# A change to a kernel

A Trainium2 kernel in raw Bass. Each change is traced through the code before it is run; then its result is given, and at the end why.

## The inputs

From the reference program:

~~~python
D_MODEL = 1024
BATCH = 1
SEQ = 1024
DEPTH = 1
HEAD_DIM = 64
BLOCK = 128
NEG_INF = -1e30
A_HEADS = 8
A_KV_HEADS = 2
A_WINDOW = 128
B_HEADS = 8
B_PATTERNS = ((128, 1), (512, 4), (2048, 16))
C_HEADS = 8
IDX_HEADS = 4
IDX_DIM = 64
TOPK_MAX = 256
D_HEADS = 8
N_BRANCH = 4
BRANCH_WIDTH = 8 * HEAD_DIM
N_ALIBI_HEADS = A_HEADS + B_HEADS + C_HEADS
D_FF = 2816
CONV_WIDTH = 3
LN_EPS = 1e-5
DEEPNORM_ALPHA = (2 * DEPTH) ** 0.25
DEEPNORM_BETA = (8 * DEPTH) ** -0.25
IN_SPLIT_SIZES = (
    A_HEADS * HEAD_DIM, A_KV_HEADS * HEAD_DIM, A_KV_HEADS * HEAD_DIM,
    B_HEADS * HEAD_DIM, B_HEADS * HEAD_DIM, B_HEADS * HEAD_DIM,
    C_HEADS * HEAD_DIM, HEAD_DIM, HEAD_DIM, IDX_HEADS * IDX_DIM, IDX_DIM, IDX_HEADS,
    D_HEADS * HEAD_DIM, D_HEADS * HEAD_DIM, D_HEADS * HEAD_DIM, D_HEADS,
)
IN_WIDTH = sum(IN_SPLIT_SIZES)
kernel_name = "hybrid_gated_parallel_mixer_deepnorm"
_drawn_inputs = setup_inputs
def setup_inputs(seed: int = 0) -> dict:
    key = jax.random.key(seed)
    ks = jax.random.split(key, 17)
    nrm = lambda k, shape, scale: jax.random.normal(k, shape, jnp.float32) * scale
    return {
        "x": nrm(ks[0], (BATCH, SEQ, D_MODEL), 1.0),
        "w_in": nrm(ks[1], (DEPTH, D_MODEL, IN_WIDTH), D_MODEL ** -0.5),
        "b_forget": jnp.linspace(1.0, 6.0, D_HEADS, dtype=jnp.float32)[None] + nrm(ks[2], (DEPTH, D_HEADS), 0.1),
        "sinks": nrm(ks[3], (DEPTH, A_HEADS), 0.5),
        "w_branch": nrm(ks[4], (DEPTH, N_BRANCH, BRANCH_WIDTH, D_MODEL), BRANCH_WIDTH ** -0.5),
        "w_gate": nrm(ks[5], (DEPTH, D_MODEL, N_BRANCH * D_MODEL), D_MODEL ** -0.5),
        "b_gate": nrm(ks[6], (DEPTH, N_BRANCH * D_MODEL), 0.1),
        "w_out": nrm(ks[7], (DEPTH, D_MODEL, D_MODEL), DEEPNORM_BETA * D_MODEL ** -0.5),
        "ln1_g": 1.0 + nrm(ks[8], (DEPTH, D_MODEL), 0.02),
        "ln1_b": nrm(ks[9], (DEPTH, D_MODEL), 0.02),
        "w_up": nrm(ks[10], (DEPTH, D_MODEL, D_FF), D_MODEL ** -0.5),
        "w_ffn_gate": nrm(ks[11], (DEPTH, D_MODEL, D_FF), D_MODEL ** -0.5),
        "conv_w": nrm(ks[12], (DEPTH, CONV_WIDTH, D_FF), CONV_WIDTH ** -0.5),
        "conv_b": nrm(ks[13], (DEPTH, D_FF), 0.02),
        "w_down": nrm(ks[14], (DEPTH, D_FF, D_MODEL), DEEPNORM_BETA * D_FF ** -0.5),
        "ln2_g": 1.0 + nrm(ks[15], (DEPTH, D_MODEL), 0.02),
        "ln2_b": nrm(ks[16], (DEPTH, D_MODEL), 0.02),
    }
def setup_inputs(seed=0):
    import zlib
    import numpy as np
    out = dict(_drawn_inputs(seed))
    spreads = {}
    factors = {'sinks': 6.62,
     'b_gate': 7.101,
     'ln1_g': 2.854,
     'ln1_b': 2.708,
     'conv_b': 8.0,
     'ln2_g': 2.863,
     'ln2_b': 2.858}
    for name, (base, spread) in spreads.items():
        noise = np.random.default_rng([zlib.crc32(name.encode()), seed]).standard_normal(out[name].shape)
        drawn = base * np.exp(spread * noise) if base else spread * noise
        out[name] = jnp.asarray(drawn.astype(out[name].dtype))
    for name, factor in factors.items():
        out[name] = (out[name] * factor).astype(out[name].dtype)
    return out
~~~

## The kernel

This version passes the check below. Parts that the changes do not touch are left out, as marked.

~~~python
import itertools
import math
from contextlib import ExitStack
import numpy as np
import concourse.bass as bass
from concourse import mybir
F32 = mybir.dt.float32
F32R = mybir.dt.float32r
BF16 = mybir.dt.bfloat16
U32 = mybir.dt.uint32
U8 = mybir.dt.uint8
ALU = mybir.AluOpType
ACT = mybir.ActivationFunctionType
P = 128
D_MODEL = 1024
SEQ = 1024
NTOK = SEQ // P
NKT = D_MODEL // P
HALF = 512
HD = 64
# ... lines 21 to 23 left out
TOPK = 256
# ... lines 25 to 32 left out
A, B, C, D = range(4)
# ... lines 34 to 43 left out
F_ROWS = slice(96, P)
F_AT = P - HEADS
DIST0 = SEQ - P
FIRST_TOPK = TOPK // P
SC_OFF = {}
SC_COLS = 0
for _i in range(FIRST_TOPK, NTOK):
    SC_OFF[_i] = SC_COLS
    SC_COLS += (_i + 1) * P
NSC = NTOK - FIRST_TOPK
IDX_UNITS = [(i, h) for i in range(FIRST_TOPK, NTOK) for h in range(IDX_HEADS)]
IDX_BANKS = [[n % 2] if (i + 1) * P <= 512 else [0, 1] for n, (i, h) in enumerate(IDX_UNITS)]
RELUS = list(itertools.accumulate(len(banks) for banks in IDX_BANKS))
# ... lines 57 to 68 stand in the diff
POOL_SUMS = 3
SPILLED = (2, 3, 4, 7)
PAIRS = HEADS // 2
O_TILES = BRANCH_WIDTH // P
O_SPLITS = O_TILES * len(BRANCH_ORDER)
# ... lines 74 to 115 left out
    return br in (B, D) or (br, pr) == (A, 0)
# ... lines 117 to 153 left out
BESIDE_LAST = {B: ((0, 2), (2, 0), (2, 1), (3, 1), (5, 2), (8, 1), (11, 0), (13, 1), (14, 0), (15, 1),
                   (18, 1), (20, 1)),
               A: ((0, 0), (0, 0), (0, 2), (1, 2), (2, 0), (2, 2), (3, 2), (4, 0), (5, 0), (5, 2),
# ... lines 157 to 163 stand in the diff
             (6, 2), (7, 0), (7, 1), (7, 2), (8, 1), (8, 1), (8, 1), (8, 2), (8, 2), (9, 2),
             (11, 0), (11, 1), (12, 0), (12, 2), (13, 2), (17, 2), (19, 2), (20, 1), (21, 1),
# ... lines 166 to 170 left out
            ((0, 2), (0, 2), (1, 2), (3, 0), (3, 1), (3, 1), (5, 2), (6, 2), (8, 2), (9, 2),
             (9, 2), (11, 0), (11, 0), (11, 1), (13, 0), (13, 2), (15, 0), (16, 2), (17, 1),
# ... lines 173 to 179 stand in the diff
GATE_TILES = [(br, dt) for br in BRANCH_ORDER for dt in STORED_GATES[br] if (br, dt) not in FILLER_GATES] + HEAD_TILES
NGATE = len(GATE_TILES) // 2
assert len(GATE_TILES) == 2 * NGATE
def placed(br, pr, g):
    if br == C:
        gates = tuple((c, "gate", h) for h, c in enumerate((0, 6))) if pr else ()
# ... lines 186 to 195 left out
    if br in (B, D):
# ... lines 197 to 202 left out
    for nb, br in enumerate(BRANCH_ORDER):
# ... lines 204 to 248 left out
def build_layer(nc, x, w_in, b_forget, sinks, w_branch, w_gate, b_gate, w_out, ln1_g, ln1_b,
# ... lines 250 to 256 left out
    with ctx:
# ... lines 258 to 261 left out
        mid = sb("mid", [P, NKT, SEQ])
# ... lines 263 to 273 left out
        heads = sb("heads", [P, 8, SEQ], F32R, mixer)
        o_t = sb("o_t", [P, 4, SEQ], F32, mixer)
        score = sb("score", [P, SC_COLS], F32, mixer)
# ... lines 277 to 281 left out
        bias, dist = aux[:, 0:SEQ], aux[:, SEQ:2 * SEQ]
# ... lines 283 to 288 left out
        forget = sb("forget", [P, 1], F32, mixer)
# ... lines 290 to 337 left out
        heads_dram = nc.dram_tensor("first_heads", [len(HEAD_TILES), P, SEQ], F32, kind="Internal").ap()
# ... lines 339 to 345 left out
        forget_set = sem("forget_set")
# ... lines 347 to 375 left out
        merge_free = sem("merge_free")
# ... lines 377 to 437 left out
        first_placed = sem("first_placed")
        banded_bias = sem("banded_bias")
        split_done = sem("split_done")
        sum_done = sem("sum_done")
        mid_stored = sem("mid_stored")
        mid_loaded = {t: sem(f"mid_loaded{t}") for t in SPILLED}
# ... lines 444 to 448 left out
        junk = o_top[:, :].bitcast(U8).rearrange("p (s x) -> p s x", s=2)
# ... lines 450 to 461 left out
        ring_list = []
# ... lines 463 to 488 left out
        def att_stat(kind, u):
            at = 6 * kind + 2 * (u // 2 % PROB_SLOTS) + u % 2
            return att[:, at:at + 1]
        def att_pair(kind, j):
# ... lines 493 to 499 stand in the diff
        def wo_source(k):
# ... lines 501 to 503 left out
        def ring_sources(step):
            kind = step[0]
            win = w_in[0]
            if kind == "iq":
                return [(w_tile(win, IQ + P * step[1], P), NKT, P, None)]
            if kind == "ik_f_iw":
                return [((w_tile(win, IK, 96), w_tile(win, IN_WIDTH - 32, 32)), NKT, P, None)]
            if kind in ("q", "k", "v"):
                col = {"q": Q_COL, "k": K_COL, "v": V_COL}[kind][step[1]]
                return [(w_tile(win, col + P * step[2], P), NKT, P, None)]
            if kind == "attn" and step[2] < PAIRS - 1:
                br, pr = step[1], step[2] + 1
                gate = [(w_tile(w_gate[0], br * D_MODEL + (gates_of(br) + pr - 1) * P, P), NKT, P, None)] if br == C and pr else []
                return [src for k in (("k", "q", "v") if br in (B, D) else ("q",)) for src in ring_sources((k, br, pr))
                        ] + gate
            if kind == "scores":
                return [(w_tile(w_gate[0], br * D_MODEL + dt * P, P), NKT, P, None) for br, dt in FILLER_GATES]
            if kind == "merge":
                br = step[1]
                res = [(w_tile(w_gate[0], br * D_MODEL, P), NKT, P, None)]
                for i in range(NKT // 2):
                    res.append((w_tile(w_branch[0, br], 2 * i * P, 2 * P, O_TILES), O_TILES, 2 * P, None))
                    if br == FINAL and i >= 2:
                        res += [wo_source(k) for k in (2 * i - 4, 2 * i - 3)]
                return res
            if kind == "outproj":
                return [wo_source(k) for k in range(4, NKT)]
            return []
# ... lines 532 to 534 left out
        for step in STEPS:
# ... lines 536 to 542 left out
        for g, (dram, *_rest) in enumerate(source for step in STEPS for source in ring_sources(step)):
            before = raw_count[g - 2] if g >= 2 else 0
# ... lines 545 to 548 left out
        def sums_of(br):
            return NKT * (BRANCH_ORDER.index(br) - 1)
# ... lines 551 to 609 left out
        def first_head(what):
            return o_t[:, 0 if what == "q" else 1, :]
        def placed_first(br, part):
            return 3 * (BRANCH_ORDER.index(br) - 1) + part
        gate_out = [o_t[:, 2, :], o_t[:, 3, :]]
        merge_places = (pair[0], chunk2, pair[1], obank2)
# ... lines 616 to 622 stand in the diff
                return prob[:, at, :]
            return (bias, dist)[at - 2] if br == FINAL else o_t[:, at - 2, :]
# ... lines 625 to 658 left out
        def _(pe):
            ring, chunks, obanks, pvs = Tally(), Tally(), Tally(), Tally()
# ... lines 661 to 760 left out
            def attention(br, pr, filler, later_filler):
# ... lines 762 to 801 left out
                def fill(parts):
                    for _ in range(parts):
                        next(filler, None)
                def fill_at(g, where):
                    fill(parts[g][where])
                    for _ in range(later[g][where] if later_filler else 0):
# ... lines 808 to 817 stand in the diff
                if beside_v(br, pr):
# ... lines 819 to 822 left out
                    fill(2)
# ... lines 824 to 827 left out
                for g in range(len(stream) + 2):
                    j, c = stream[g] if g < len(stream) else (NGROUPS, 1)
                    fill_at(g, 0)
                    for p, u in asked(br, pr, g):
# ... lines 832 to 835 left out
                        if p == 0 and br != B and u in (4, 8):
                            pe.wait_ge(first_placed, placed_first(br, u // 4 + 1))
# ... lines 838 to 842 left out
                    if g == 2:
                        pe.wait_ge(chunk_free, chunk_base[1])
                        if pr == 0 and merge_tiles.n:
                            pe.wait_ge(merge_free, merge_tiles.n)
# ... lines 847 to 1155 left out
        def _(sp):
            ring = Tally()
            def load_weights(source):
                dram, kt, cols, _k = source
                g = ring.next() - 1
                if g >= 2:
                    sp.wait_ge(lo_ready, g - 1)
                at = 0
                for view in dram if isinstance(dram, tuple) else (dram,):
                    width = view.shape[-1]
                    sp.dma_start(ring_view(w_raw, g, kt, cols)[:, :, at:at + width], view
                                 ).then_inc(raw_loaded[g % 2], 16)
                    at += width
# ... lines 1169 to 1205 left out
            def load_heads(br):
                at = BRANCH_ORDER.index(br) - 1
                if at == 0:
                    sp.wait_ge(merge_free, 4)
                else:
                    sp.wait_ge(sum_done, sums_of(BRANCH_ORDER[at]) + 4)
                for what in ("q", "k"):
                    tile = GATE_TILES.index((what, br))
                    sp.wait_ge(gate_stored[tile % 2], 16 * (tile // 2 + 1))
                    sp.dma_start(first_head(what), tile_kept((what, br))).then_inc(heads_loaded, 16)
            def load_gate_tile(br, dt):
                at = BRANCH_ORDER.index(br)
                if dt == 1 or br == FINAL and dt < 4:
                    sp.wait_ge(obank_full, 16 * (at + 1))
# ... lines 1220 to 1228 stand in the diff
                    tile = GATE_TILES.index((br, dt))
                    sp.wait_ge(gate_stored[tile % 2], 16 * (tile // 2 + 1))
                sp.dma_start(gate_home(br, dt), gates_dram[br, dt]).then_inc(gate_in[gate_place(br, dt)], 16)
            def store_out(t):
                sp.wait_ge(out_ready, t + 1)
                sp.dma_start(out[0, t * P:(t + 1) * P, :], mid[:, t, :]).then_inc(out_stored, 16)
# ... lines 1235 to 1251 left out
            for t in range(4, NTOK):
                sp.dma_start(mid[:, t, :], x[0, t * P:(t + 1) * P, :]).then_inc(x_loaded[t], 16)
                if t == 4:
                    load_weights(ring_sources(STEPS[2])[0])
            def forget_bias(h):
                if h == 0:
                    sp.wait_ge(c_stored, 16)
                sp.wait_ge(bias_used, h + 1)
                sp.dma_start((bias, dist)[h % 2][:, :], c_dram[h].partition_broadcast(P)
                             ).then_inc(c_bias[h % 2], 16)
            for step in STEPS[3:]:
                late = step[0] == "attn" and step[1] == D and 0 < step[2] < PAIRS - 1
                if step[0] == "scores":
# ... lines 1265 to 1278 stand in the diff
                    for k in range(2):
# ... lines 1280 to 1296 left out
                if step == ("attn", B, 0):
                    sp.dma_start(convb[:, :], conv_b[0].rearrange("(c p) -> p c", p=P),
                                 allow_slow_non_contiguous=True).then_inc(late_params, 16)
# ... lines 1300 to 1308 stand in the diff
                    else:
                        forget_bias(2 * step[2] + 1)
                if step[0] == "outproj":
                    for row, t in enumerate(ROWS):
                        sp.wait_ge(split_done, O_SPLITS + row + 1)
                        sp.dma_start(mid[:, row, :], x[0, t * P:(t + 1) * P, :]).then_inc(x_loaded[t], 16)
                    for n in range(2):
                        load_up(n)
                    for row, t in enumerate(ROWS):
# ... lines 1318 to 1322 left out
                        sp.dma_start(x1_dram[t * P:(t + 1) * P, :], mid[:, row, :]).then_inc(x1_stored[row], 16)
# ... lines 1324 to 1374 left out
        def _(act):
            ring, chunks, obanks, pts, vparts = Tally(), Tally(), Tally(), Tally(), Tally()
            tiles, halves, staged_at = (Tally(), Tally()), Tally(), {}
            def split_weights(n=1):
                for _ in range(n):
                    g = ring.next() - 1
                    kt, cols, k_out = ring_list[g]
                    act.wait_ge(raw_loaded[g % 2], raw_count[g])
                    if k_out is not None:
                        if k_out == 4:
                            act.wait_ge(*next(told for told in reversed(tile_released[:g]) if told))
                    elif g >= 2:
                        act.wait_ge(*tile_released[split_order[split_index[g] - 2]])
                    if ring_at["gates",] <= g < ring_at["gates",] + 2:
                        act.wait_ge(gate_product, GATE_ENDS[split_index[g] % 2] + 1)
                    nc.scalar.activation(split_into(0, g), w_raw[:, g % 2, 0:kt * cols],
                                         ACT.Copy).then_inc(hi_ready, 1)
            def ahead():
                if ring.n < len(ring_list):
                    split_weights()
# ... lines 1395 to 1487 left out
            def exps(br, pr, u):
                h, e, i, k0, n = units_of(br, pr)[u]
                act.wait_ge(pair_free[0], tiles[0].next())
                span = slice(0, n)
                if br == A:
                    act.wait_ge(sink_set, 2 * SINKS.index((pr, u // 2)) + u % 2 + 1)
                    span = slice(0, n + 1)
                last = nc.scalar.activation(prob_slot(br, u)[:, span], prob_slot(br, u)[:, span], ACT.Exp,
                                            bias=att_stat(0, u), scale=-1.0, accum_out=att_stat(1, u))
                if u % 2 == 1:
                    last.then_inc(exp_done, 1)
            def q_hi(br, pr, e, src, cols=slice(0, SEQ)):
                part(heads[0:HD, e, cols], src, scale=q_scale(br, 2 * pr + e))
            def k_hi(e, src, rows=(0, 1), cols=slice(0, SEQ)):
                for r in rows:
                    part(heads[r * HD:(r + 1) * HD, 2 + 2 * e, cols], src)
# ... lines 1504 to 1529 left out
            def attention(br, pr):
# ... lines 1531 to 1557 left out
                for g in range(len(stream) + 3):
# ... lines 1559 to 1572 left out
                    if pr == PAIRS - 1 and -2 <= g - len(stream) <= 0:
                        k = g - len(stream) + 2
                        nc.scalar.activation(o_hi[:, k, :], o_t[:, k, :], ACT.Copy).then_inc(o_hi_ready, 1)
            def spill(t):
                act.dma_start(merged_dram[SPILLED.index(t)], mid[:, t, :]).then_inc(mid_stored, 16)
# ... lines 1578 to 1581 left out
            def first_heads(br):
                at = BRANCH_ORDER.index(br)
                act.wait_ge(merge_full, NKT * at)
                act.wait_ge(heads_loaded, 32 * at)
                first_half(br, 0)
            def first_half(br, s):
                q_hi(br, 0, 0, first_head("q")[0:HD, half_cols(s)], half_cols(s))
# ... lines 1589 to 1600 stand in the diff
            for step in STEPS:
                kind = step[0]
                if kind == "x":
                    for n in range(2 * NTOK):
# ... lines 1605 to 1608 left out
                        if n == 13:
                            act.wait_ge(forget_set, 1)
# ... lines 1611 to 1619 left out
                elif kind == "iq":
# ... lines 1621 to 1626 left out
                    if step[1] == 0:
                        act.wait_ge(forget_set, 2)
# ... lines 1629 to 1660 left out
                elif kind == "v_c":
                    for c in range(2):
                        t = chunk_in().rearrange("p (t c) -> p t c", c=P)
                        part(v_view1[:, 4 * c:4 * c + 4, 0:HD], t[:, :, HD:P])
# ... lines 1665 to 1672 stand in the diff
                        tiles[0].next()
                        if unit < 2:
# ... lines 1675 to 1738 left out
                elif kind == "merge":
                    br = step[1]
                    if br == D:
                        for t in SPILLED:
                            act.dma_start(mid[:, t, :], merged_dram[SPILLED.index(t)]).then_inc(mid_loaded[t], 16)
                    def merged_hi(k):
                        if k < POOL_SUMS:
                            act.wait_ge(sum_done, sums_of(FINAL) + k + 1)
# ... lines 1747 to 1749 left out
                    for dt in range(2, NKT):
                        while ring.n <= ring_at[step] + (FINAL_WEIGHTS if br == FINAL else MERGE_WEIGHTS).get(dt, 0):
                            ahead()
                        if br == FINAL:
                            merged_hi(dt - 2)
                            if dt == 5:
                                act.wait_ge(merged, 1)
                                act.dma_start(bias[:, :], ln1_g[0].partition_broadcast(P)).then_inc(ln_loaded, 16)
                                act.dma_start(dist[:, :], ln1_b[0].partition_broadcast(P)).then_inc(ln_loaded, 16)
                            if dt >= gates_of(br):
# ... lines 1760 to 1762 left out
                                part(gate_home(br, dt), early_gates[:, EARLY_GATES[dt], :], ACT.Sigmoid,
                                     bias=gate_bias_of(br, dt))
                        if br == B and dt - 3 in SPILLED:
                            act.wait_ge(merge_free, merge_at(B) + dt - 2)
                            spill(dt - 3)
                    if br == FINAL:
                        while ring.n <= ring_at["outproj",]:
                            ahead()
# ... lines 1771 to 1778 stand in the diff
                                act.wait_ge(merge_free, merge_at(B) + t + 1)
                                spill(t)
                elif kind == "outproj":
                    for _tile in range(2):
                        ahead()
                    def x1_hi(row):
# ... lines 1785 to 1794 left out
                        else:
                            if j == 0:
                                act.wait_ge(lo_ready, len(ring_list))
# ... lines 1798 to 1817 left out
                elif kind == "up":
                    for q in range(2, len(PRODUCTS)):
# ... lines 1820 to 1830 left out
                        elif p == 3:
# ... lines 1832 to 1840 left out
                            nc.scalar.activation(conv_s[:, :], up_s[:, :], ACT.Identity, scale=convw[:, 2, n:n + 1],
                                                 bias=convb[:, n:n + 1]).then_inc(conv_set, 1)
# ... lines 1843 to 1870 left out
        def _(pool):
            ring, sums, own_steps = Tally(), Tally(), Tally()
            def own(ins):
                ins.then_inc(pool_step, 1)
                pool.wait_ge(pool_step, own_steps.next())
            def split_weights(n=1):
                for _ in range(n):
                    g = ring.next() - 1
                    kt, cols, _k = ring_list[g]
                    pool.wait_ge(hi_ready, g + 1)
                    nc.gpsimd.tensor_tensor(split_into(1, g), w_raw[:, g % 2, 0:kt * cols],
                                            split_into(0, g).bitcast(F32),
                                            ALU.subtract).then_inc(lo_ready, 1)
# ... lines 1884 to 1909 left out
            def distances():
# ... lines 1911 to 1917 left out
            def set_sinks(pr, j):
                for u in (2 * j, 2 * j + 1) if pr < PAIRS else ():
                    h, e, i, k0, n = units_of(A, pr)[u]
                    nc.gpsimd.tensor_scalar(prob_slot(A, u)[:, n:n + 1], sink_neg[:, h:h + 1], 1.0, 1.0,
                                            ALU.mult, ALU.mult).then_inc(sink_set, 1)
# ... lines 1923 to 1956 left out
            def make_bias(pr):
                for e in range(2):
                    nc.gpsimd.tensor_scalar(head_bias(A, pr, e), dist_a[:], SLOPES[A][2 * pr + e], 1.0,
                                            ALU.mult, ALU.mult).then_inc(banded_bias, 1)
            needed = 0
            for step in STEPS:
                needed += len(ring_sources(step))
                if step[0] in ("x", "ik_f_iw", "iq", "iw", "scores"):
                    if step[0] == "x":
                        split_weights(2)
                        pool.wait_ge(params_loaded, 32)
                        nc.gpsimd.tensor_scalar(sink_neg[:], sink[:], -1.0, None, ALU.mult).then_inc(consts_ready, 1)
# ... lines 1969 to 1979 left out
                elif step[0] == "merge":
                    br = step[1]
                    for dt in range(NKT if br != FINAL else POOL_SUMS):
                        split_weights(ring_at[step] + 1 + (FINAL_WEIGHTS if br == FINAL else MERGE_WEIGHTS).get(dt, 0) - ring.n)
                        if br == FINAL:
# ... lines 1985 to 1991 stand in the diff
                        normalise(br, 0)
                    if pr == 0:
                        normalise(br, 1)
                    for g in range(len(chunk_stream(br)) + 2):
# ... lines 1996 to 1998 left out
                        if br == A and pr < PAIRS - 1 and g == 4:
                            make_bias(pr + 1)
                        if splits_at(br, pr, g):
# ... lines 2002 to 2015 stand in the diff
                        pool.wait_ge(bias_used, 2 + HEADS)
                        distances().then_inc(dist_ready, 1)
# ... lines 2018 to 2034 left out
        def _(dve):
            chunks, obanks, parts, own_steps = Tally(), Tally(), Tally(), Tally()
            tiles, halves, pts, exps_done, keys = (Tally(), Tally()), Tally(), Tally(), Tally(), Tally()
            def own(ins):
                ins.then_inc(vec_step, 1)
                dve.wait_ge(vec_step, own_steps.next())
# ... lines 2041 to 2054 left out
            def forget_sums():
# ... lines 2056 to 2063 left out
                nc.vector.tensor_tensor_scan(az, ones, z, 0.0, ALU.mult, ALU.add).then_inc(forget_set, 1)
            def topk_search():
                low, cand = (stat[:, 24 + 8 * k:24 + 8 * k + NSC].bitcast(U32) for k in (1, 2))
                count = stat[:, 56:56 + NSC]
# ... lines 2068 to 2087 left out
                for bit in range(30, -1, -1):
                    own(nc.vector.scalar_tensor_tensor(cand, low, 1 << bit, marks[0], ALU.bitwise_or, ALU.bitwise_xor))
                    yield
                    yield from count_at_least(cand.bitcast(F32))
                    hit = marks[1]
# ... lines 2093 to 2098 stand in the diff
                own(nc.vector.tensor_copy(kept[0], marks[0]))
                marks[:] = kept
            def topk_distances():
                limit = stat[:, 40:40 + NSC]
                above = stat[:, 56:56 + NSC]
                need = stat[:, 24:24 + NSC]
                for i in range(FIRST_TOPK, NTOK):
# ... lines 2106 to 2114 stand in the diff
                    yield
                    own(nc.vector.tensor_tensor_scan(rank, equal, equal, 0.0, ALU.add, ALU.bypass))
                    yield
                    left = equal
                    own(nc.vector.scalar_tensor_tensor(left, rank, need[:, b:b + 1], equal, ALU.is_gt, ALU.mult))
# ... lines 2120 to 2126 stand in the diff
            def ln_counts():
                count, tmp, di = mid[:, 0, :], mid[:, 1, :], mid[:, 2, :].bitcast(U32)
                own(nc.vector.tensor_scalar(count, dist[:], 128.0, None, ALU.is_le))
                yield
# ... lines 2131 to 2147 left out
            def biased(br, pr, u):
# ... lines 2149 to 2157 left out
                if br == B:
                    add = head_bias(B, pr, e)[:, DIST0 - i * P:SEQ]
                elif br == A:
                    add = head_bias(A, pr, e)[:, 2 * P - n:2 * P]
                elif br == D:
                    add = head_bias(D, pr, e)[:, 0:n]
                else:
                    scale = SLOPES[C][h]
                    add = dist_a[:, 2 * P - n:2 * P] if i < FIRST_TOPK else score[:, SC_OFF[i]:SC_OFF[i] + n]
                src = pair_in(0)[:, score_at(br, u):SEQ]
                nc.vector.tensor_tensor_reduce(
                    out=prob_slot(br, u)[:, 0:n], in0=src[:, 0:n], in1=add, scale=scale,
                    scalar=sink_neg[:, h:h + 1] if br == A else 3e38, op0=ALU.add, op1=ALU.min,
                    accum_out=att_stat(0, u)).then_inc(pair_free[0], 1)
# ... lines 2172 to 2174 left out
            def inverse(br, j):
                dve.wait_ge(exp_done, exps_done.next())
                nc.vector.reciprocal(att_pair(3, j), att_pair(1, j)).then_inc(rsum_ready, 1)
            def q_lo(br, pr, e, src, cols=slice(0, SEQ)):
                act_wrote()
                return nc.vector.scalar_tensor_tensor(
                    heads[HD:P, e, cols], src, q_scale(br, 2 * pr + e),
                    heads[0:HD, e, cols].bitcast(F32), ALU.mult, ALU.subtract)
            def k_lo(e, src, rows=(0, 1), cols=slice(0, SEQ)):
                for r in rows:
                    last = lo_part(heads[r * HD:(r + 1) * HD, 3 + 2 * e, cols], src,
                                   heads[r * HD:(r + 1) * HD, 2 + 2 * e, cols], len(rows) if r == rows[0] else 0)
                return last
# ... lines 2188 to 2225 left out
            def attention(br, pr):
# ... lines 2227 to 2235 left out
                def outputs(j):
# ... lines 2237 to 2239 left out
                    nc.vector.tensor_tensor(o_t[e * HD:(e + 1) * HD, pr, m // 2 * HALF:(m // 2 + 1) * HALF],
                                            obank[o % 2][HD:P, :], o_top[0:HD, :], ALU.add).then_inc(obank_free, 1)
# ... lines 2242 to 2253 stand in the diff
                waiting, early = (1 if pr == 0 else None), True
                for g in range(len(stream) + 3):
# ... lines 2256 to 2262 left out
                    if waiting is not None and early:
                        inverse(br, waiting)
# ... lines 2265 to 2267 left out
                    if waiting is not None:
                        inverse(br, waiting)
# ... lines 2270 to 2275 left out
                    if br == A and waiting is not None:
                        inverse(br, waiting)
# ... lines 2278 to 2280 left out
                    for what, h in placed(br, pr, g):
                        place(br, pr + 1, what, h)
# ... lines 2283 to 2288 stand in the diff
            def make_bias(pr, e):
                own(nc.vector.scalar_tensor_tensor(head_bias(B, pr, e), dist[:], SLOPES[B][2 * pr + e],
                                                   mid[:, 1, :], ALU.mult, ALU.add))
# ... lines 2292 to 2299 left out
            def o_lo(br, k):
                dve.wait_ge(o_hi_ready, O_TILES * BRANCH_ORDER.index(br) + k + 1)
                lo_part(o_low(br)[:, k, :], o_t[:, k, :], o_hi[:, k, :], 0).then_inc(split_done, 1)
            def ln_partial(t, s, which):
                own(nc.vector.bn_stats(ln_stat(t, which)[:, 8 + 6 * s:14 + 6 * s], mid[:, t, half_cols(s)]))
            def ln_variance(t, which):
                st = ln_stat(t, which)
                own(nc.vector.bn_aggr(st[:, 0:2], st[:, 8:20]))
                nc.vector.tensor_scalar(st[:, 3:4], st[:, 1:2], LN_EPS, None, ALU.add).then_inc(vec_part, 1)
# ... lines 2309 to 2374 left out
            def weight_sums(last):
                while summed.n <= min(last, len(PRODUCTS) - 1):
# ... lines 2377 to 2380 left out
                    up, gate = up_raw[:, n % 2, :], gate_raw[:, n % 2, :]
# ... lines 2382 to 2401 left out
            def topk_parts(parts):
                if obanks.n:
                    dve.wait_ge(obank_free, obanks.n)
                for _ in range(parts):
                    next(topk, None)
                topk_done.next(parts)
# ... lines 2408 to 2413 left out
            def gated(br, dt):
                gate, src = gate_home(br, dt), merge_places[dt % 4]
                if dt == 0:
                    dve.wait_ge(pair_free[1], tiles[1].next())
                elif dt < gates_of(br):
                    at = gate_place(br, dt)
                    dve.wait_ge(gate_in[at], gates_in[at].next(16))
# ... lines 2421 to 2453 stand in the diff
                    dve.wait_ge(consts_ready, 1)
# ... lines 2455 to 2484 left out
                elif kind == "q":
# ... lines 2486 to 2491 left out
                    q_lo(step[1], step[2], 1, src[HD:P, :]).then_inc(pair_free[k], 1)
# ... lines 2493 to 2501 left out
                elif kind == "k":
# ... lines 2503 to 2505 left out
                    src = pair_in(k)
# ... lines 2507 to 2513 stand in the diff
                                       2 * (1 - r))
# ... lines 2515 to 2517 left out
                elif kind in ("iw", "v_c"):
                    for c in range(2):
# ... lines 2520 to 2523 left out
                        else:
# ... lines 2525 to 2536 stand in the diff
                    src = pair_in(1)
                    nc.vector.tensor_copy(stage(step[1]), src[:, :]).then_inc(pair_free[1], 1)
                elif kind == "scores":
                    for i in range(FIRST_TOPK, NTOK):
# ... lines 2541 to 2557 left out
                elif kind == "gates":
                    dve.wait_ge(filler_taken, len(FILLER_GATES))
                    for q, (n, p) in enumerate(GATE_PRODUCTS):
# ... lines 2561 to 2564 left out
                        if p == 6:
# ... lines 2566 to 2568 left out
                            minus(a_right, first, bank, ALU.add).then_inc(gate_combined, 1)
                        elif p == 5:
# ... lines 2571 to 2574 left out
                            minus(b_right, first, bank, ALU.add).then_inc(gate_combined, 1)
                        elif p == 7:
                            dve.wait_ge(gate_combined, 5 * n + COMBINED[5])
                            minus(b_right, b_right, bank, ALU.add).then_inc(gate_combined, 1)
                        elif p == 3:
                            dve.wait_ge(gate_combined, 5 * n + COMBINED[6])
                            minus(a_right, a_right, bank, ALU.add).then_inc(gate_combined, 1)
                        elif p == 4:
                            minus(b_left, first, bank, ALU.add).then_inc(gate_combined, 1)
# ... lines 2584 to 2588 left out
                elif kind == "osplit":
                    for k in range(0 if step[1] == FINAL else 2, O_TILES):
                        o_lo(step[1], k)
                elif kind == "merge":
# ... lines 2593 to 2612 stand in the diff
                        merged_lo(NKT - 1)
                elif kind == "outproj":
                    def token_sums(row):
# ... lines 2616 to 2627 left out
                        nc.vector.scalar_tensor_tensor(
                            token_block(3, 1, j), e2.rearrange("p (k t) -> p k t", k=4), 1.0,
                            token_block(3, 0, j).bitcast(F32), ALU.mult, ALU.subtract).then_inc(b_ready, 1)
# ... lines 2631 to 2776 left out
    for step in steps():
# ... lines 2778 to 2802 left out
~~~

## The check

Each version is built for the chip and then run in the instruction-level simulator with its race detector on. The run must end, and the outputs must be finite and agree with the reference within bounds. A version can fail by a data race, a semaphore race, a deadlock, NaN or inf, wrong values, a read of memory that it has not written, or a refusal by the build. The simulator fills memory that was never written with NaN and refuses most reads of bytes that still belong to an earlier tile.

## Change 1, to the kernel above

~~~diff
--- before.py
+++ after.py
@@ -57,12 +57,11 @@
 PT_SLOTS = 3
 BANDED_PLACE = 2 * P + 8
 PROB_SLOTS = 3
-TOPK_GATES = {1: 2, 6: 2, 2: 2, 5: 2, 7: 2, 3: 2, 4: 2}
-SEARCH_PARTS = 191
-DISTANCE_PARTS = 6
-EARLY_ROWS = 4
-LATE_DISTANCES = 5
-ROWS_BESIDE = 6
+TOPK_GATES = {1: 3, 6: 2, 2: 2, 5: 2, 7: 2, 3: 2, 4: 2}
+SEARCH_PARTS = 191 + NSC
+DISTANCE_PARTS = 5
+MERGE_ROWS = {B: 3, D: 2, A: 1}
+MERGE_PARTS = {B: (8, 2), D: (4, 1), A: (3, 1)}
 BRANCH_ORDER = (B, D, A, C)
 FINAL = BRANCH_ORDER[-1]
 GATE_HOMES = 6
@@ -157,7 +156,7 @@
                    (6, 1), (7, 1), (8, 1), (8, 1), (9, 2), (9, 2)),
                D: ((0, 1), (0, 1), (1, 2), (3, 0), (3, 0), (5, 2), (7, 2), (8, 2), (10, 2), (11, 2),
                    (14, 2), (14, 2))}
-BESIDE_C = (((0, 0), (0, 2), (1, 1), (1, 1), (2, 2), (3, 0), (3, 1), (6, 0), (6, 2), (8, 1),
+BESIDE_C = (((0, 0), (3, 0), (3, 1), (6, 0), (6, 2), (8, 1),
              (10, 1), (11, 2), (12, 2), (14, 0), (17, 2), (18, 2), (20, 2), (21, 1),
              (21, 2)),
             ((0, 2), (0, 2), (3, 0), (3, 0), (3, 1), (4, 2), (5, 1), (5, 2), (5, 2), (6, 0),
@@ -173,7 +172,7 @@
              (17, 2), (18, 1), (19, 0), (21, 2), (21, 2)))
 AHEAD = {A: 4}
 EARLY_GATES = {NKT - 3: 4, NKT - 2: 5, NKT - 1: 7}
-FIRST_C = 4
+FIRST_C = (4, 5)
 FILLER_GATES = [(B, 1), (B, 2), (B, 3)]
 STORED_GATES = {B: range(1, NKT), A: range(1, NKT), D: range(1, NKT), C: range(1, NKT - len(EARLY_GATES))}
 HEAD_TILES = [(what, br) for br in BRANCH_ORDER[1:] for what in ("q", "k")]
@@ -493,7 +492,7 @@
             at = 6 * kind + 2 * (j % PROB_SLOTS)
             return att[:, at:at + 2]
         def head_bias(br, pr, e):
-            return {A: (bias[:, HALF * (pr % 2):] if pr else o_t[:, 3, :])[:, 2 * P * e:2 * P * (e + 1)], B: (bias[:, :], mid[:, 5, :])[e],
+            return {A: (bias[:, HALF * (pr % 2):] if pr else o_t[:, 2, :])[:, 2 * P * e:2 * P * (e + 1)], B: (bias[:, :], mid[:, 5, :])[e],
                     D: (bias, dist)[e][:, :]}[br]
         def w_tile(src, c0, cols, kt=NKT):
             return src.rearrange("(k p) c -> p k c", p=P)[:, 0:kt, c0:c0 + cols]
@@ -616,7 +615,9 @@
         def merge_at(br):
             return NKT * BRANCH_ORDER.index(br)
         def gate_place(br, dt):
-            return dt % 2 if br == FINAL and dt >= 4 else dt % GATE_HOMES
+            if br == FINAL:
+                return dt % 2 if dt >= 4 else dt
+            return dt if dt < GATE_HOMES else dt - 2
         def gate_home(br, dt):
             at = gate_place(br, dt)
             if at < 2:
@@ -808,10 +809,11 @@
                         next(later_filler, None)
                 chunk_base = chunk_bases(br, pr, chunks.n)
                 if (br, pr) == (C, 0):
-                    fill(FIRST_C)
+                    fill(FIRST_C[0])
                     pe.wait_ge(first_placed, placed_first(br, 1))
                     scores(br, pr, 0)
                     scores(br, pr, 1)
+                    fill(FIRST_C[1])
                 if pr == 0:
                     scores(br, pr, 2)
                     scores(br, pr, 3)
@@ -1220,9 +1222,9 @@
                 elif dt < GATE_HOMES and br != FINAL:
                     sp.wait_ge(split_done, O_TILES * at + dt - 1)
                 elif br == B:
-                    sp.wait_ge(merge_free, merge_at(br) + dt - GATE_HOMES + 1)
+                    sp.wait_ge(merge_free, merge_at(br) + dt - 1)
                 else:
-                    sp.wait_ge(sum_done, sums_of(br) + (1 if br == FINAL else dt - GATE_HOMES + 1))
+                    sp.wait_ge(sum_done, sums_of(br) + (1 if br == FINAL else dt - 1))
                 if (br, dt) in FILLER_GATES:
                     sp.wait_ge(filler_stored[FILLER_GATES.index((br, dt))], 16)
                 else:
@@ -1265,14 +1267,21 @@
                     sp.dma_start(gate_bias[:, :], b_gate[0].rearrange("(c p) -> p c", p=P),
                                  allow_slow_non_contiguous=True).then_inc(late_params, 16)
                 if step[0] == "heads":
+                    for source in ring_sources(("v", step[1], 0)) if step[1] != C else ():
+                        load_weights(source)
                     load_heads(step[1])
+                    if step[1] == D:
+                        forget_bias(0)
+                        forget_bias(1)
+                    for dt in range(GATE_HOMES, NKT):
+                        load_gate_tile(BRANCH_ORDER[BRANCH_ORDER.index(step[1]) - 1], dt)
                 for n, source in enumerate(ring_sources(step)):
-                    if step in (("q", B, 0), ("k", B, 0)):
+                    if step in (("q", B, 0), ("k", B, 0), ("v", D, 0), ("v", A, 0)):
                         continue
                     if n == 1 and late:
                         forget_bias(2 * step[2] + 1)
                     if step[0] == "merge":
-                        for dt in {3: range(1, 4), 4: (4,)}.get(n, ()) if step[1] == FINAL else {3: range(1, 6), 4: (6, 7)}.get(n, ()):
+                        for dt in {3: range(1, 4), 4: (4,)}.get(n, ()) if step[1] == FINAL else {3: range(1, 6)}.get(n, ()):
                             load_gate_tile(step[1], dt)
                     load_weights(source)
                 if step[0] == "gates":
@@ -1300,9 +1309,6 @@
                     for j in range(NCONV):
                         sp.dma_start(convw[:, j, :], conv_w[0, j].rearrange("(c p) -> p c", p=P),
                                      allow_slow_non_contiguous=True).then_inc(late_params, 16)
-                if step == ("v", D, 0):
-                    forget_bias(0)
-                    forget_bias(1)
                 if step[0] == "attn" and step[1] == D:
                     if step[2] < PAIRS - 1:
                         forget_bias(2 * step[2] + 2)
@@ -1589,12 +1595,14 @@
                 k_hi(0, first_head("k")[0:HD, half_cols(s)], cols=half_cols(s))
             def other_heads(br):
                 first_half(br, 1)
+                q_hi(br, 0, 1, first_head("q")[HD:P, :])
+                if br != C:
+                    k_hi(1, first_head("k")[HD:P, :])
                 if br == D:
                     act.wait_ge(merge_free, merge_at(B) + NKT)
                     spill(NKT - 1)
-                q_hi(br, 0, 1, first_head("q")[HD:P, :])
-                if br != C:
-                    k_hi(1, first_head("k")[HD:P, :])
+                if br == C:
+                    ahead()
             pt_released = released_chunks()
             for t in range(4):
                 act.dma_start(mid[:, t, :], x[0, t * P:(t + 1) * P, :]).then_inc(x_loaded[t], 16)
@@ -1665,8 +1673,10 @@
                     other_heads(C)
                 elif kind == "v":
                     tiles[1].next()
-                    for u in range(2):
-                        exps(step[1], step[2], u)
+                    exps(step[1], step[2], 0)
+                    if step[1] != B:
+                        ahead()
+                    exps(step[1], step[2], 1)
                 elif kind == "scores":
                     banks = Tally()
                     for unit, (i, h) in enumerate(IDX_UNITS):
@@ -1771,8 +1781,6 @@
                         merged_hi(NKT - 2)
                         ahead()
                         merged_hi(NKT - 1)
-                    else:
-                        ahead()
                     if br == B:
                         for t in SPILLED:
                             if NKT - 4 < t < NKT - 1:
@@ -1985,7 +1993,15 @@
                             pool.wait_ge(merge_free, merge_at(br) + dt + 1)
                             nc.gpsimd.tensor_tensor(mid[:, dt, :], mid[:, dt, :], gate_home(br, dt), ALU.add
                                                     ).then_inc(sum_done, 1)
-                    split_weights(min(needed + 2, len(ring_list)) - ring.n)
+                    if br == D:
+                        pool.wait_ge(sum_done, sums_of(D) + 2)
+                        for j in range(PROB_SLOTS):
+                            set_sinks(0, j)
+                        pool.wait_ge(sum_done, sums_of(D) + NKT - 1)
+                        make_bias(0)
+                    split_weights(min(needed + (2 if br == FINAL else 1), len(ring_list)) - ring.n)
+                elif step[0] == "heads":
+                    pass
                 elif step[0] == "attn":
                     br, pr = step[1], step[2]
                     if (br, pr) == (C, 0):
@@ -2002,14 +2018,6 @@
                             split_weights()
                 else:
                     split_weights(min(needed + (1 if step[0] == "v" else 2), len(ring_list)) - ring.n)
-                    if step == ("heads", A):
-                        pool.wait_ge(sum_done, sums_of(D) + NKT - 2)
-                        make_bias(0)
-                        pool.wait_ge(sum_done, sums_of(D) + NKT - 1)
-                        set_sinks(0, 0)
-                        pool.wait_ge(sum_done, sums_of(D) + NKT)
-                        for j in range(1, PROB_SLOTS):
-                            set_sinks(0, j)
                     if step[0] == "v":
                         normalise(step[1], 0)
                     if step == ("osplit", D):
@@ -2093,6 +2101,14 @@
                     own(nc.vector.tensor_scalar(hit, count, float(TOPK), None, ALU.is_ge))
                     own(nc.vector.scalar_tensor_tensor(low, hit, bit, low, ALU.logical_shift_left, ALU.bitwise_or))
                 own(nc.vector.tensor_tensor(cand, low, marks[0], ALU.bitwise_xor))
+                yield
+                for i in range(FIRST_TOPK, NTOK):
+                    b = i - FIRST_TOPK
+                    own(nc.vector.tensor_scalar(junk[:, 0, 0:(i + 1) * P], score[:, SC_OFF[i]:SC_OFF[i] + (i + 1) * P],
+                                                cand.bitcast(F32)[:, b:b + 1], None, ALU.is_gt, ALU.add,
+                                                accum_out=count[:, b:b + 1]))
+                    if b < NSC - 1:
+                        yield
             marks = [chunk[0][:, 8 * k:8 * k + NSC].bitcast(U32) for k in range(2)]
             def topk_leaves_psum():
                 kept = [stat[:, 24 + 24 * k:24 + 24 * k + NSC].bitcast(U32) for k in range(2)]
@@ -2106,9 +2122,6 @@
                     n, b = (i + 1) * P, i - FIRST_TOPK
                     s = score[:, SC_OFF[i]:SC_OFF[i] + n]
                     equal, rank = prob[:, 2, 0:n], bias[:, 0:n]
-                    own(nc.vector.tensor_scalar(junk[:, 0, 0:n], s, limit[:, b:b + 1], None, ALU.is_gt, ALU.add,
-                                                accum_out=above[:, b:b + 1]))
-                    yield
                     own(nc.vector.tensor_scalar(need[:, b:b + 1], above[:, b:b + 1], -1.0, float(TOPK),
                                                 ALU.mult, ALU.add))
                     own(nc.vector.tensor_scalar(equal, s, limit[:, b:b + 1], None, ALU.is_equal))
@@ -2120,7 +2133,7 @@
                     yield
                     own(nc.vector.scalar_tensor_tensor(left, s, limit[:, b:b + 1], left, ALU.is_lt, ALU.add))
                     yield
-                    if b == EARLY_ROWS:
+                    if b == MERGE_ROWS[B]:
                         dve.wait_ge(dist_ready, 1)
                     own(nc.vector.scalar_tensor_tensor(s, left, HUGE, dist[:, DIST0 - i * P:SEQ], ALU.mult, ALU.max))
                     yield
@@ -2242,12 +2255,14 @@
                 if (br, pr) == (C, 0):
                     biased(br, pr, 0)
                     biased(br, pr, 1)
+                    gated(A, NKT - 1)
+                    inverse(br, 0)
                     first_half(br, 1)
-                    other_head(br)
-                    inverse(br, 0)
                 if pr == 0:
                     biased(br, pr, 2)
                     biased(br, pr, 3)
+                if (br, pr) == (C, 0):
+                    other_query(br).then_inc(first_placed, 1)
                 if beside_v(br, pr):
                     pt(0, 0)
                     v_lo(0)
@@ -2283,6 +2298,8 @@
                     if br == B and pr < PAIRS - 1 and g in (8, 20):
                         dve.wait_ge(pair_free[0], tiles[0].n)
                         make_bias(pr + 1, g == 20)
+                    if (br, pr, g) == (C, 0, 1):
+                        add_gated(A, NKT - 1)
                     if g == len(stream) and pr == PAIRS - 1:
                         for k in range(0 if br == FINAL else 2):
                             o_lo(br, k)
@@ -2421,33 +2438,23 @@
                 dve.wait_ge(merge_full, merge_at(br) + dt + 1)
                 out = mid[:, dt, :] if br == B else gate
                 nc.vector.tensor_tensor(out, src[:, :], gate, ALU.mult).then_inc(merge_free, 1)
-                if br in (A, D):
-                    if br == D and dt in SPILLED:
-                        dve.wait_ge(mid_loaded[dt], 16)
-                    dve.wait_ge(merge_free, merge_at(br) + dt + 1)
-                    nc.vector.scalar_tensor_tensor(mid[:, dt, :], mid[:, dt, :], 1.0, gate, ALU.mult, ALU.add
-                                                   ).then_inc(sum_done, 1)
+                if br in (A, D) and (br, dt) != (A, NKT - 1):
+                    add_gated(br, dt)
                 if br == FINAL and dt >= POOL_SUMS:
                     dve.wait_ge(merge_free, merge_at(br) + dt + 1)
                     nc.vector.scalar_tensor_tensor(mid[:, dt, :], mid[:, dt, :], 1.0, gate, ALU.mult, ALU.add
                                                    ).then_inc(merged, 1)
+            def add_gated(br, dt):
+                if br == D and dt in SPILLED:
+                    dve.wait_ge(mid_loaded[dt], 16)
+                dve.wait_ge(merge_free, merge_at(br) + dt + 1)
+                nc.vector.scalar_tensor_tensor(mid[:, dt, :], mid[:, dt, :], 1.0, gate_home(br, dt), ALU.mult, ALU.add
+                                               ).then_inc(sum_done, 1)
             def first_half(br, s):
                 q_lo(br, 0, 0, first_head("q")[0:HD, half_cols(s)], half_cols(s))
                 k_lo(0, first_head("k")[0:HD, half_cols(s)], cols=half_cols(s)).then_inc(first_placed, 1)
-            def first_heads(br):
-                before = BRANCH_ORDER[BRANCH_ORDER.index(br) - 1]
-                first_half(br, 0)
-                gated(before, NKT - 1)
-                dve.wait_ge(merge_free, merge_at(before) + NKT)
-                if before != B:
-                    dve.wait_ge(sum_done, sums_of(before) + NKT)
-            def other_head(br):
-                last = q_lo(br, 0, 1, first_head("q")[HD:P, :])
-                if br != C:
-                    last = k_lo(1, first_head("k")[HD:P, :])
-                last.then_inc(first_placed, 1)
-            nc.vector.memset(forget[F_ROWS, :], 0.0).then_inc(forget_set, 1)
-            own(nc.vector.memset(bias[F_ROWS, :], 1.0))
+            def other_query(br):
+                return q_lo(br, 0, 1, first_head("q")[HD:P, :])
             for step in STEPS:
                 kind = step[0]
                 if kind == "ik_f_iw":
@@ -2507,7 +2514,10 @@
                     k_lo(0, src[0:HD, :])
                     k_lo(1, src[HD:P, :]).then_inc(pair_free[k], 1)
                 elif kind == "heads":
-                    first_heads(step[1])
+                    first_half(step[1], 0)
+                    if step[1] != C:
+                        first_half(step[1], 1)
+                        gated(BRANCH_ORDER[BRANCH_ORDER.index(step[1]) - 1], NKT - 1)
                 elif kind == "ik_f_iw":
                     for r in range(2):
                         last = lo_part(ik_lo[r * HD:(r + 1) * HD, :], pair[0][0:HD, :], ik_hi[r * HD:(r + 1) * HD, :],
@@ -2525,12 +2535,13 @@
                             nc.vector.tensor_copy(iw_t[:, b, :], t[:, :, IW_ROW:IW_ROW + IDX_HEADS]).then_inc(chunk_free, 1)
                     dve.wait_ge(chunk_free, chunks.n)
                 elif kind == "v":
-                    if step[1] != B:
-                        first_half(step[1], 1)
                     biased(step[1], step[2], 0)
                     if step[1] != B:
-                        other_head(step[1])
+                        other_query(step[1])
+                        k_lo(1, first_head("k")[HD:P, :], (0,))
                     biased(step[1], step[2], 1)
+                    if step[1] != B:
+                        k_lo(1, first_head("k")[HD:P, :], (1,)).then_inc(first_placed, 1)
                     inverse(step[1], 0)
                     if step[1] == D:
                         dve.wait_ge(mid_stored, 16 * len(SPILLED))
@@ -2593,20 +2604,20 @@
                     br = step[1]
                     def merged_lo(k):
                         lo_part(act_lo[:, k, :], mid[:, k, :], act_hi[:, k, :]).then_inc(split_done, 1)
-                    if br == D:
-                        topk_parts(LATE_DISTANCES)
-                    elif br == A:
+                    if br != FINAL:
+                        distances = MERGE_ROWS[br] * DISTANCE_PARTS - MERGE_PARTS[br][0]
+                        topk_parts(MERGE_PARTS[br][0])
+                    if br == A:
                         own(nc.vector.tensor_copy(dist_a[:], dist[:, SEQ - 2 * P:SEQ]))
                     for dt in range(NKT if br == FINAL else NKT - 1):
                         if br == FINAL and dt >= gates_of(br):
                             act_wrote()
                         gated(br, dt)
-                        if br == B and dt < ROWS_BESIDE:
-                            topk_parts(EARLY_ROWS * DISTANCE_PARTS // ROWS_BESIDE)
-                            if dt == ROWS_BESIDE - 1:
+                        if br != FINAL and distances > 0:
+                            topk_parts(min(MERGE_PARTS[br][1], distances))
+                            distances -= MERGE_PARTS[br][1]
+                            if br == B and distances <= 0:
                                 signal().then_inc(bias_used, 2)
-                        elif br == D:
-                            topk_parts(((NSC - EARLY_ROWS) * DISTANCE_PARTS - LATE_DISTANCES) // (NKT - 1))
                         if br == FINAL and dt >= 1:
                             merged_lo(dt - 1)
                     if br == FINAL:
~~~

### Trace

1. Hunks in the diff's order.
 - Constants: `TOPK_GATES`, `SEARCH_PARTS` (191 to 191 + NSC), `DISTANCE_PARTS` (6 to 5), new `MERGE_ROWS`/`MERGE_PARTS`.
 - `BESIDE_C` loses filler entries; `FIRST_C` becomes the pair (4, 5).
 - `head_bias` for A, pair 0: `o_t[:, 3, :]` becomes `o_t[:, 2, :]`.
 - `gate_place`: tiles 6 and 7 move from places 0, 1 to 4, 5.
 - PE attention for (C, 0): fill split in two.
 - SP: gate-load waits become `dt - 1`; "heads" now loads v weights, `forget_bias(0)` and `(1)`, and gate tiles 6 and 7; merge loads only 1 to 5.
 - ACT: `other_heads` reordered, "v" `exps` separated by `ahead()`, one `ahead()` dropped from merge.
 - Pool: `set_sinks` and `make_bias(0)` move to the end of merge D; "heads" does nothing.
 - DVE: counts move from `topk_distances` into the search; `gated(A, 7)` and its sum move into attention (C, 0); `first_heads`/`other_head` become `other_query` and inline calls; two memsets beside them (`forget[F_ROWS, :]`, `bias[F_ROWS, :]`) go; "heads", "v" and "merge" are re-sequenced.

2. Search counts. Is `SEARCH_PARTS` consistent? NSC = 8 - 2 = 6. The added code yields once before the loop and after five of six rows, so six extra yields; 191 + 6 = 197 agrees. `topk_distances` loses one yield per row, and 6 to 5 agrees. `count` and `above` are both `stat[:, 56:56 + NSC]`, so the value arrives under the moved reader's name. `cand` is written under `own` before the count reads it. However, `topk_leaves_psum` makes `kept` from columns 24 + 24k, which are 24 to 29 and 48 to 53; neither covers 56 to 61. This closes.

3. Distance totals. `MERGE_ROWS` B: 3 × 5 = 15, minus 8 is 7, in parts of 2, 2, 2, 1 over dt 0 to 3; then `bias_used` rises by 2 when `distances` reaches -1. D: 10 - 4 = 6 singles over dt 0 to 5. A: 5 - 3 = 2 singles. The sum is 15 + 10 + 5 = 30 = 6 × 5. The `dist_ready` wait moves to b == 3, row 3 being the first row outside merge B. The signal in merge B is raised once, since `distances > 0` is false afterwards. The arithmetic closes.

4. Gate places. For B, D and A, dt 0 to 5 keep places 0 to 5, and dt 6, 7 take 4, 5. The SP wait for dt 6 is `dt - 1` = 5 sums in D and A, 5 products (`merge_free`) in B (dt 0 to 4), so place 4's reader is done; for dt 7 it is 6, place 5's reader. For FINAL, dt 0 to 3 keep their places and higher ones alternate 0, 1, as before. `gates_in[at].next(16)` counts by place, so for B, D and A the order within places 4 and 5 is dt 4 then 6, 5 then 7. This agrees.

5. `sum_done` for A. Does delaying `gated(A, 7)` starve a waiter? `load_heads(C)` waits for `sums_of(C) + 4` = 8 × 2 + 4 = 20, out of A's 9th to 16th sums counted after D: `sums_of(C)` is 8 × (3 - 1) = 16, so 20 includes FINAL's sums by number unless `BRANCH_ORDER[at]` is the previous branch. With `at = BRANCH_ORDER.index(C) - 1` = 2, `BRANCH_ORDER[2]` is A, and `sums_of(A)` = 8, giving 12. That is A's fourth sum and is reached inside merge A. No starvation here.

6. Which lines filled the bytes and semaphores of the removed memsets? The old lines stood just before `for step in STEPS`: `nc.vector.memset(forget[F_ROWS, :], 0.0).then_inc(forget_set, 1)` and `own(nc.vector.memset(bias[F_ROWS, :], 1.0))`. The hunk's new side has `def other_query(br)`, its return, and then `for step in STEPS:`. No added line anywhere in the diff memsets `forget` or raises `forget_set`.

7. Who still waits on `forget_set`? ACT, in step "x", prints `if n == 13:` with `act.wait_ge(forget_set, 1)`. Later, in "iq" with `step[1] == 0`, it prints `act.wait_ge(forget_set, 2)`. Both are context lines that the diff leaves alone.

8. Who still raises it? One printed increment remains: the scan in `forget_sums`, `nc.vector.tensor_tensor_scan(az, ones, z, 0.0, ALU.mult, ALU.add).then_inc(forget_set, 1)`. In the passing code, the memset gives 1 and the scan gives 2, which matches the two waits exactly. Could a left-out line raise it further? Were there another unit before n == 13, the first wait would not need the memset, and the value 2 would no longer mean that the scan had ended. The pairing of thresholds 1 and 2 with a memset and a scan speaks against it.

9. The trip at run time. ACT reaches n = 13 of the 16 trips in step "x" with `forget_set` at 0. The only remaining increment is the forget-gate scan, named for the sums over the gate taken from the `ik_f_iw` projection. That projection needs x converted, and ACT does the remaining trips 14 and 15 and every later weight high part (`hi_ready`). ACT's queue is strict FIFO by the Trainium skill's PSUM page, so nothing behind the wait runs. Pool's `split_weights` waits for `hi_ready`, PE waits on the splits, and DVE waits on PE. The scan is never reached. Even if it were, the count would be 1 and the "iq" wait for 2 would never pass.

10. The other consequence of the removal: `forget[F_ROWS, :]` and the ones in `bias[F_ROWS, :]` lose their printed writer, so rows 96 to 119 would be unwritten for a reader. That reader lies behind the stalled wait, so it comes second.

11. Remaining places, briefly. Pool's `set_sinks(0, j)` after two D sums and `make_bias(0)` into `o_t[:, 2, :]` after seven, with `gate_out` also on that buffer, cannot be fully settled from printed lines; all are far past step "x".

12. Forecast: the stalled ACT wait is met first and on every schedule, since its threshold has lost its increment. The races conceivable in the reshuffled merge phase come much later. A hang is expected, with only an unseen increment of `forget_set` against it.

Verdict before the run: it deadlocks (chance of passing: 4 in 100).

### Result

The version deadlocked.

~~~text
DeadlockException: Deadlock detected!
simulate(): machine quiescent with 24 timeline(s) still parked — deadlock:
  core 0 I-12924: parked on SemWait { wait: SyncWait { sync_type: semaphore, id: 116, ant_name: Some("lo_ready"), wait_mode: sem_ge_imm, wait_value: Some(3), wait_reg: None }, receive_overhead_ns: 0 }
  core 0 I-14037: parked on SemWait { wait: SyncWait { sync_type: semaphore, id: 108, ant_name: Some("forget_set"), wait_mode: sem_ge_imm, wait_value: Some(1), wait_reg: None }, receive_overhead_ns: 4 }
  core 0 I-18017: parked on SemWait { wait: SyncWait { sync_type: semaphore, id: 109, ant_name: Some("params_loaded"), wait_mode: sem_ge_imm, wait_value: Some(32), wait_reg: None }, receive_overhead_ns: 35 }
  core 0 I-19502: parked on SemWait { wait: SyncWait { sync_type: semaphore, id: 228, ant_name: Some("act_part"), wait_mode: sem_ge_imm, wait_value: Some(15), wait_reg: None }, receive_overhead_ns: 7 }
[cut]
~~~

## Trying a fix

Steps 6 to 9 found this fault. The message parks I-14037 on `forget_set` at 1, ACT's wait at `n == 13`. The removed memset supplied that count, and the scan supplies the second. The `bias[F_ROWS, :]` memset was lost beside it, as step 10 notes, and must return too.

~~~diff
--- before.py
+++ after.py
@@ -2456,4 +2456,6 @@
             def other_query(br):
                 return q_lo(br, 0, 1, first_head("q")[HD:P, :])
+            nc.vector.memset(forget[F_ROWS, :], 0.0).then_inc(forget_set, 1)
+            own(nc.vector.memset(bias[F_ROWS, :], 1.0))
             for step in STEPS:
                 kind = step[0]
~~~

The two memsets again run before DVE's first step, so `forget_set` reaches 1 without anything from ACT and the scan later brings it to 2. `own` counts itself through `own_steps`, so every later `vec_step` threshold shifts along with it. The bytes are those of the passing version. The risk is a second fault that the stall hid: a race in the moved gate tiles, the sinks and bias that Pool now writes in merge D, or the late `gated(A, NKT - 1)`. Chance of passing: 80 in 100.

The patched version passed the check.

The run confirms that both memset lines, back at their old place, close the stall, and that nothing it hid fails the check; the patched version was not run on a chip. The patch cures the fault and takes back no part of the change but the removal of these two lines. No run tested the `bias[F_ROWS, :]` line alone, so its need is not proven. The risks named in the forecast did not show.

## Why change 1 failed

A wait for at least a count ends only if enough increments reach the semaphore without depending on what stands behind that wait. One increment may serve several waits, but here the two counts come from two instructions. `act.wait_ge(forget_set, 1)` stands for the memset and `act.wait_ge(forget_set, 2)` for the scan. Before the change, the memset stood ahead of DVE's step loop and waited for nothing, so the first threshold was met on every schedule. A chip would be harmed too: the Trainium skill's hang guide lists unsatisfiable semaphore waits as a cause of hangs.

The trace in hindsight. The forecast was right, for the right cause; steps 6 to 9 decided it.

Step 10 says of both tiles "rows 96 to 119 would be unwritten". `F_ROWS = slice(96, P)` is rows 96 to 127, and the `bias` memset covers all 32. The writer of the last `forget` rows is not printed.

Step 7 calls the two waits "context lines". They stand in the printed kernel, and no hunk of the diff shows them; that the diff leaves them alone is right.

Step 9's "Pool's `split_weights` waits for `hi_ready`" and "DVE waits on PE" likely misplace the stall: the message shows `params_loaded` 32 and `act_part` 15.

Step 5 first takes 20, then corrects it to 12, which recounts. Step 8 argued about unseen increments from the pairing of thresholds, and the run bears it out.

The patched version restores step 10's writers. It keeps the reshuffle doubted in step 11, which passed in the simulator.

To carry over. When a change deletes or moves lines, check whether any of them, setup lines beside a deleted helper included, carried a semaphore increment or the first write of a tile. Recount every surviving wait on that semaphore, and look for what still reads the tile.
